# A change to a kernel

A Trainium2 kernel in Tile. Each change is traced through the code before it is run; then its result is given, and at the end why.

## The inputs

From the reference program:

~~~python
D_MODEL = 2048
BATCH = 1
SEQ = 256
DEPTH = 1
HEAD_DIM = 128
N_HEADS_DSA = 8
N_HEADS_MOBA = 8
KV_LATENT = 256
IDX_HEADS = 16
IDX_DIM = 64
DSA_TOPK_MAX = 256
MOBA_BLOCK = 256
MOBA_TOPK_MAX = 3
N_MEM = 256
N_HEADS_MEM = 4
D_FF = -(-8 * D_MODEL // (3 * 256)) * 256
ATTN_Q_BLOCK = 128
MOBA_Q_BLOCK = 64
DSA_WIDTH = N_HEADS_DSA * HEAD_DIM
MOBA_WIDTH = N_HEADS_MOBA * HEAD_DIM
MEM_WIDTH = N_HEADS_MEM * HEAD_DIM
SPLIT_SIZES = (DSA_WIDTH, KV_LATENT, IDX_HEADS * IDX_DIM, IDX_DIM, IDX_HEADS,
               MOBA_WIDTH, MOBA_WIDTH, MOBA_WIDTH, D_MODEL, D_MODEL)
IN_WIDTH = sum(SPLIT_SIZES)
ALPHA = (2.0 * DEPTH) ** 0.25
BETA = (8.0 * DEPTH) ** -0.25
LN_EPS = 1e-5
kernel_name = 'hybrid_dsa_moba_gated_deepnorm'
_drawn_inputs = setup_inputs
def setup_inputs(seed: int = 0) -> dict:
    key = jax.random.key(seed)
    ks = jax.random.split(key, 20)
    f32 = jnp.float32
    def nrm(k, shape, scale):
        return jax.random.normal(k, shape, f32) * scale
    v_off = sum(SPLIT_SIZES[:7])
    col_scale = jnp.ones((IN_WIDTH,), f32).at[v_off:v_off + MOBA_WIDTH].set(BETA)
    kv_scale = jnp.ones((2 * MEM_WIDTH,), f32).at[MEM_WIDTH:].set(BETA)
    return {
        'x': nrm(ks[0], (BATCH, SEQ, D_MODEL), 1.0),
        'mem': nrm(ks[1], (BATCH, N_MEM, D_MODEL), 1.0),
        'w_in': nrm(ks[2], (DEPTH, D_MODEL, IN_WIDTH), D_MODEL ** -0.5) * col_scale,
        'b_gate': nrm(ks[3], (DEPTH, 2, D_MODEL), 0.02),
        'kv_norm_g': 1.0 + nrm(ks[4], (DEPTH, KV_LATENT), 0.02),
        'idx_k_norm_g': 1.0 + nrm(ks[5], (DEPTH, IDX_DIM), 0.02),
        'idx_k_norm_b': nrm(ks[6], (DEPTH, IDX_DIM), 0.02),
        'w_uk': nrm(ks[7], (DEPTH, N_HEADS_DSA, HEAD_DIM, KV_LATENT), HEAD_DIM ** -0.5),
        'w_uv': nrm(ks[8], (DEPTH, N_HEADS_DSA, KV_LATENT, HEAD_DIM), BETA * KV_LATENT ** -0.5),
        'w_o_dsa': nrm(ks[9], (DEPTH, DSA_WIDTH, D_MODEL), BETA * DSA_WIDTH ** -0.5),
        'w_o_moba': nrm(ks[10], (DEPTH, MOBA_WIDTH, D_MODEL), BETA * MOBA_WIDTH ** -0.5),
        'w_out': nrm(ks[11], (DEPTH, D_MODEL, D_MODEL), BETA * D_MODEL ** -0.5),
        'w_q_mem': nrm(ks[12], (DEPTH, D_MODEL, MEM_WIDTH), D_MODEL ** -0.5),
        'w_kv_mem': nrm(ks[13], (DEPTH, D_MODEL, 2 * MEM_WIDTH), D_MODEL ** -0.5) * kv_scale,
        'w_o_mem': nrm(ks[14], (DEPTH, MEM_WIDTH, D_MODEL), BETA * MEM_WIDTH ** -0.5),
        'w_ffn_in': nrm(ks[15], (DEPTH, D_MODEL, 2 * D_FF), BETA * D_MODEL ** -0.5),
        'w_ffn_out': nrm(ks[16], (DEPTH, D_FF, D_MODEL), BETA * D_FF ** -0.5),
        'ln_g': 1.0 + nrm(ks[17], (DEPTH, 3, D_MODEL), 0.02),
        'ln_b': nrm(ks[18], (DEPTH, 3, D_MODEL), 0.02),
    }
def setup_inputs(seed=0):
    import zlib
    import numpy as np
    out = dict(_drawn_inputs(seed))
    spreads = {}
    factors = {'b_gate': 8.0, 'kv_norm_g': 8.0, 'idx_k_norm_g': 8.0, 'idx_k_norm_b': 8.0}
    for name, (base, spread) in spreads.items():
        noise = np.random.default_rng([zlib.crc32(name.encode()), seed]).standard_normal(out[name].shape)
        drawn = base * np.exp(spread * noise) if base else spread * noise
        out[name] = __import__('jax').numpy.asarray(drawn.astype(out[name].dtype))
    for name, factor in factors.items():
        out[name] = (out[name] * factor).astype(out[name].dtype)
    return out
~~~

## The kernel

This version passes the check below.

~~~python
from contextlib import ExitStack
import numpy as np
import concourse.bass as bass
import concourse.tile as tile
from concourse import mybir
from concourse._compat import with_exitstack
from concourse.masks import make_identity
F32 = mybir.dt.float32
F32R = mybir.dt.float32r
AF = mybir.ActivationFunctionType
ALU = mybir.AluOpType
AX = mybir.AxisListType
P = 128
S = 256
NT = S // P
D = 2048
ND = D // P
HD = 128
NH = 8
LAT = 256
IH = 16
IDIM = 64
TOPK = min(256, S // 4)
NMH = 4
DFF = 5632
C_QD, C_KV, C_QI = 0, 1024, 1280
C_KI, C_QM, C_KM, C_VM = 2304, 2384, 3408, 4432
C_GA, C_GB = 5456, 7504
ALPHA = float(2.0 ** 0.25)
EPS = 1e-5
SCALE = float(HD ** -0.5)
BIG = 1e30
TAKEN = -3e38
KC = 2
NTURN = 2
W = 512
class Side:
    def __init__(self):
        self.queue = []
    def add(self, gen):
        self.queue.append(gen)
    def step(self, n=1):
        while n > 0 and self.queue:
            try:
                next(self.queue[0])
                n -= 1
            except StopIteration:
                self.queue.pop(0)
    def finish(self):
        while self.queue:
            self.step(1)
@with_exitstack
def trunk(ctx: ExitStack, tc: tile.TileContext, a, out: bass.AP):
    nc = tc.nc
    const = ctx.enter_context(tc.tile_pool(name="const", bufs=1))
    big = ctx.enter_context(tc.tile_pool(name="big", bufs=16))
    stream = ctx.enter_context(tc.tile_pool(name="stream", bufs=3))
    work = ctx.enter_context(tc.tile_pool(name="work", bufs=2))
    acc = ctx.enter_context(tc.tile_pool(name="acc", bufs=4, space=bass.MemoryType.PSUM))
    aux = ctx.enter_context(tc.tile_pool(name="aux", bufs=4, space=bass.MemoryType.PSUM))
    dram = ctx.enter_context(tc.tile_pool(name="dram", bufs=4, space=bass.MemoryType.DRAM))
    side = Side()
    last = [None]
    later = []
    def flush():
        for g in list(later):
            try:
                next(g)
            except StopIteration:
                later.remove(g)
    count = [0]
    def nm(s):
        count[0] += 1
        return f"{s}_{count[0]}"
    def b8(dtype=F32R):
        return big.tile([P, D], dtype, tag="b8", name=nm("b8"))
    def ps_aux(dtype=F32):
        return aux.tile([P, W], dtype, tag="aux", name=nm("aux"))
    def ps_acc():
        return acc.tile([P, W], F32, tag="acc", name=nm("acc"))
    def stage(dtype=F32):
        return work.tile([P, W], dtype, tag="stage", name=nm("stage"), bufs=4)
    def f(ap):
        return ap.bitcast(F32)
    class Quad:
        def __init__(self, k=4, t=256):
            self.t = b8()
            self.mixed = False
            self.hi = self.t[:, :1024].rearrange("p (k t) -> p k t", k=k)
            self.lo = self.t[:, 1024:].rearrange("p (k t) -> p k t", k=k)
    def split(hi, lo, src, eng=None):
        nc.scalar.activation(hi, src, AF.Copy)
        (eng or nc.vector).tensor_tensor(lo, src, f(hi), op=ALU.subtract)
    ident = const.tile([P, P], F32, name="ident")
    make_identity(nc, ident)
    identr = const.tile([P, P], F32R, name="identr")
    nc.vector.tensor_copy(identr, ident)
    mhalf = const.tile([P, 1], F32, name="mhalf")
    nc.gpsimd.memset(mhalf, -0.5)
    dist, dsel = [], []
    for tt in range(NT):
        k = P * (tt + 1)
        di = const.tile([P, k], F32, name=f"dist{tt}")
        nc.gpsimd.iota(di, pattern=[[-1, k]], base=tt * P, channel_multiplier=1,
                       allow_small_or_imprecise_dtypes=True)
        nc.gpsimd.affine_select(out=di, in_=di, pattern=[[-1, k]], compare_op=ALU.is_ge, fill=BIG,
                                base=tt * P, channel_multiplier=1)
        dist.append(di)
        dsel.append(const.tile([P, k], F32, name=f"dsel{tt}"))
    def row_of(src, n, name):
        t = const.tile([P, n], F32, name=name)
        nc.sync.dma_start(t, src.partition_broadcast(P))
        return t
    def bias_chunk(src):
        t = work.tile([P, W], F32, tag="bias", name=nm("bias"), bufs=3)
        nc.sync.dma_start(t, src.partition_broadcast(P))
        return t
    def rstd(dst, var, scale):
        nc.gpsimd.tensor_scalar(dst, var, scale, EPS, op0=ALU.mult, op1=ALU.add)
        nc.gpsimd.tensor_tensor(dst, dst, mhalf, op=ALU.pow)
    def to_quad(q, tt, src):
        p = ps_aux()
        for i in range(4):
            nc.tensor.transpose(p[:, i * P:(i + 1) * P], src[:, i * P:(i + 1) * P], ident)
        sl = slice(tt * P, (tt + 1) * P)
        pv = p.rearrange("p (k t) -> p k t", k=4)
        split(q.hi[:, :, sl], q.lo[:, :, sl], pv)
    def later_quad(q, tt, src):
        to_quad(q, tt, src)
        yield
    def turn(q, src, mixed=True, step=4):
        q.mixed = mixed
        t = work.tile([P, S // 32, P], F32, tag="turn", name=nm("turn"), bufs=NTURN)
        for i in range(4):
            nc.sync.dma_start(t[32 * i:32 * i + 32], src[:, i * P:(i + 1) * P].rearrange("(t i) c -> i t c", i=32))
        yield
        tr = work.tile([P, 4, S], F32, tag="tr", name=nm("tr"))
        v = t.rearrange("p t (j k) -> p k t j", k=4) if mixed else t.rearrange("p t (k j) -> p k t j", k=4)
        for k in range(0, 4, step):
            ks = slice(k, k + step)
            for i in range(k, k + step):
                nc.vector.transpose(tr[:, i, :], v[:, i])
            nc.scalar.activation(q.hi[:, ks, :], tr[:, ks, :], AF.Copy)
            yield
            nc.vector.tensor_tensor(q.lo[:, ks, :], tr[:, ks, :], f(q.hi[:, ks, :]), op=ALU.subtract)
    def spill():
        return dram.tile([S, W], F32, tag="spill", name=nm("spill"))
    def keep(d, tt, src):
        nc.sync.dma_start(d[tt * P:(tt + 1) * P, :], src)
    def chunk_in(pieces, c, n, held=False, mixed=False, fine=None, eng=None):
        raw = stream.tile([P, KC, W], F32, tag="raw", name=nm("raw"), bufs=4)
        at = 0
        for w in pieces:
            m = w.shape[1]
            if mixed:
                g = c * KC // 4
                rows = w[g * W:(g + 1) * W, :].rearrange("(p k) n -> p k n", k=4)[:, c * KC % 4:c * KC % 4 + KC, :]
            else:
                rows = w[c * KC * P:(c + 1) * KC * P, :].rearrange("(k p) n -> p k n", p=P)
            for k in ([slice(i, i + 1) for i in range(KC)] if fine else [slice(0, KC)]):
                last[0] = nc.sync.dma_start(raw[:, k, at:at + m], rows[:, k, :])
                if fine:
                    next(fine, None)
            at += m
        t = b8() if held else stream.tile([P, D], F32R, tag="hl", name=nm("hl"))
        hi, lo = [t[:, i * KC * W:(i + 1) * KC * W].rearrange("p (k n) -> p k n", k=KC) for i in range(2)]
        for k in ([slice(i, i + 1) for i in range(KC)] if fine else [slice(0, KC)]):
            split(hi[:, k, :n], lo[:, k, :n], raw[:, k, :n], eng)
        return hi, lo
    def chunk_mm(o, act, tt, c, kts, n, w):
        hi, lo = w
        sl = slice(tt * P, (tt + 1) * P)
        for kk in range(KC):
            k = c * KC + kk
            q = act[k // 4]
            xh, xl = q.hi[:, k % 4, sl], q.lo[:, k % 4, sl]
            nc.tensor.matmul(o[:, :n], xh, hi[:, kk, :n], start=k == 0, stop=False)
            nc.tensor.matmul(o[:, :n], xh, lo[:, kk, :n], start=False, stop=False)
            nc.tensor.matmul(o[:, :n], xl, hi[:, kk, :n], start=False, stop=k == kts - 1)
    def product(act, pieces, steps=1, before=None, first=None, seq=0, stream_seq=0, done=None):
        n = sum(w.shape[1] for w in pieces)
        kts = pieces[0].shape[0] // P
        nchunk = kts // KC
        out = [ps_acc() for _ in range(NT)]
        for c in range(nchunk - seq):
            w = chunk_in(pieces, c, n, mixed=act[c * KC // 4].mixed, fine=first if c == 0 else None)
            if first is not None and c == 0:
                for _ in first:
                    pass
            if before is not None:
                before(c)
            for tt in range(NT):
                chunk_mm(out[tt], act, tt, c, kts, n, w)
            flush()
            side.step(steps)
        if seq:
            ws = []
            for i, c in enumerate(range(nchunk - seq, nchunk)):
                ws.append(chunk_in(pieces, c, n, held=i >= stream_seq, mixed=act[c * KC // 4].mixed, eng=nc.gpsimd if i % 4 == 2 else None))
                chunk_mm(out[0], act, 0, c, kts, n, ws[-1])
                side.step(steps)
            done(0, out[0])
            for i, c in enumerate(range(nchunk - seq, nchunk)):
                chunk_mm(out[1], act, 1, c, kts, n, ws[i])
                side.step(steps)
            done(1, out[1])
        elif done is not None:
            for tt in range(NT):
                done(tt, out[tt])
        return out
    def mm3(o, lh, ll, rh, rl, start, stop):
        nc.tensor.matmul(o, lh, rh, start=start, stop=False)
        nc.tensor.matmul(o, lh, rl, start=False, stop=False)
        nc.tensor.matmul(o, ll, rh, start=False, stop=stop)
    x, mem = a["x"][0], a["mem"][0]
    w_in = a["w_in"][0]
    xT = [Quad() for _ in range(4)]
    def load_x(c):
        if c % 2 and c < 6:
            j = (c + 1) // 2
            for _ in turn(xT[j], x[:, j * W:(j + 1) * W]):
                pass
    def first_x():
        raw = stream.tile([P, NT, W], F32, tag="raw", name=nm("raw"), bufs=4)
        for tt in range(NT):
            nc.sync.dma_start(raw[:, tt, :], x[tt * P:(tt + 1) * P, :W])
            yield
            to_quad(xT[0], tt, raw[:, tt, :])
    x0 = first_x()
    next(x0)
    qi = []
    for g in range(2):
        ps = product(xT, [w_in[:, C_QI + g * W:C_QI + (g + 1) * W]], before=load_x if g == 0 else None, first=x0 if g == 0 else None)
        t = b8().rearrange("p (h t) -> p h t", h=8)
        for tt in range(NT):
            sl = slice(tt * P, (tt + 1) * P)
            qs = work.tile([P, 8, 2, IDIM], F32R, tag="tr", name=nm("tr"))
            pv = ps[tt].rearrange("p (h d) -> p h d", h=8)
            split(qs[:, :, 0, :], qs[:, :, 1, :], pv)
            for i in range(2):
                p = ps_aux(F32R)
                for j in range(4):
                    nc.tensor.transpose(p[:, j * P:(j + 1) * P],
                                        qs[:, i * 4 + j, :, :].rearrange("p a b -> p (a b)"), identr)
                pt = f(p).rearrange("p (h t) -> p h t", h=4)
                nc.scalar.activation(t[:, i * 4:i * 4 + 4, sl], pt, AF.Copy)
        qi.append(t)
    kvg = row_of(a["kv_norm_g"][0], LAT, "kvg")
    kig = row_of(a["idx_k_norm_g"][0], IDIM, "kig")
    kib = row_of(a["idx_k_norm_b"][0], IDIM, "kib")
    widx = const.tile([P, NT, IH], F32, name="widx")
    ckv = [stage()[:, :LAT] for _ in range(NT)]
    ckT = const.tile([P, 2, 2, S], F32R, name="ckT")
    kiA = const.tile([P, S], F32R, name="kiA")
    kiB = const.tile([P, S], F32R, name="kiB")
    ukT, uv = [], []
    def latent_weights():
        raw = b8(F32)
        nc.sync.dma_start(raw.rearrange("p (h c) -> p h c", h=NH), a["w_uk"][0].rearrange("h d c -> d h c"))
        rawv = b8(F32)
        for cc in range(2):
            nc.sync.dma_start(rawv[:, cc * 1024:(cc + 1) * 1024].rearrange("p (h d) -> p h d", h=NH),
                              a["w_uv"][0][:, cc * P:(cc + 1) * P, :].rearrange("h c d -> c h d"))
        yield
        for cc in range(2):
            q = b8()
            for g in range(2):
                p = ps_aux()
                for i in range(4):
                    h = g * 4 + i
                    nc.tensor.transpose(p[:, i * P:(i + 1) * P],
                                        raw[:, h * LAT + cc * P:h * LAT + (cc + 1) * P], ident)
                split(q[:, g * W:(g + 1) * W], q[:, 1024 + g * W:1024 + (g + 1) * W], p)
                yield
            ukT.append(q)
        for cc in range(2):
            q = b8()
            split(q[:, :1024], q[:, 1024:], rawv[:, cc * 1024:(cc + 1) * 1024])
            uv.append(q)
            yield
    side.add(latent_weights())
    ps = product(xT, [w_in[:, C_KV:C_QI], w_in[:, C_KI:C_QM]])
    for tt in range(NT):
        sl = slice(tt * P, (tt + 1) * P)
        p = ps[tt]
        junk = stage()
        ssq = work.tile([P, 1], F32, tag="ssq", name=nm("ssq"))
        nc.scalar.activation(junk[:, :LAT], p[:, :LAT], AF.Square, accum_out=ssq)
        r = work.tile([P, 1], F32, tag="rst", name=nm("rst"))
        rstd(r, ssq, 1.0 / LAT)
        nc.vector.scalar_tensor_tensor(ckv[tt], p[:, :LAT], r, kvg, op0=ALU.mult, op1=ALU.mult)
        st = work.tile([P, 6], F32, tag="st1", name=nm("st1"))
        mv = work.tile([P, 2], F32, tag="mv1", name=nm("mv1"))
        nc.vector.bn_stats(st, p[:, LAT:LAT + IDIM])
        nc.vector.bn_aggr(mv, st)
        r2 = work.tile([P, 1], F32, tag="rst2", name=nm("rst2"))
        rstd(r2, mv[:, 1:2], 1.0)
        kn = work.tile([P, IDIM], F32, tag="kn", name=nm("kn"))
        nc.vector.tensor_scalar(kn, p[:, LAT:LAT + IDIM], mv[:, 0:1], r2, op0=ALU.subtract, op1=ALU.mult)
        nc.vector.tensor_tensor(kn, kn, kig, op=ALU.mult)
        nc.vector.tensor_tensor(kn, kn, kib, op=ALU.add)
        nc.scalar.activation(widx[:, tt, :], p[:, LAT + IDIM:LAT + IDIM + IH], AF.Copy, scale=float(IH ** -0.5))
        ks = work.tile([P, 2, 2, IDIM], F32R, tag="ks", name=nm("ks"), bufs=1)
        nc.vector.tensor_copy(ks[:, 0, 0, :], kn)
        nc.vector.tensor_tensor(ks[:, 0, 1, :], kn, f(ks[:, 0, 0, :]), op=ALU.subtract)
        nc.vector.tensor_copy(ks[:, 1, 1, :], f(ks[:, 0, 0, :]))
        nc.vector.tensor_copy(ks[:, 1, 0, :], f(ks[:, 0, 1, :]))
        pk = ps_aux(F32R)
        for i in range(2):
            nc.tensor.transpose(pk[:, i * P:(i + 1) * P], ks[:, i, :, :].rearrange("p a b -> p (a b)"), identr)
        nc.vector.tensor_copy(kiA[:, sl], f(pk[:, 0:P]))
        nc.vector.tensor_copy(kiB[:, sl], f(pk[:, P:2 * P]))
        pc = ps_aux()
        for cc in range(2):
            nc.tensor.transpose(pc[:, cc * P:(cc + 1) * P], ckv[tt][:, cc * P:(cc + 1) * P], ident)
        split(ckT[:, 0, :, sl], ckT[:, 1, :, sl], pc[:, :2 * P].rearrange("p (c t) -> p c t", c=2))
    khT, vh = [], []
    def latent_heads():
        for g in range(2):
            q = Quad()
            for i in range(2):
                p = ps_aux()
                for j in range(2):
                    h = g * 4 + i * 2 + j
                    for cc in range(2):
                        w = ukT[cc]
                        mm3(p[:, j * S:(j + 1) * S], w[:, h * P:(h + 1) * P], w[:, 1024 + h * P:1024 + (h + 1) * P],
                            ckT[:, 0, cc, :], ckT[:, 1, cc, :], cc == 0, cc == 1)
                pv = p.rearrange("p (k t) -> p k t", k=2)
                split(q.hi[:, 2 * i:2 * i + 2, :], q.lo[:, 2 * i:2 * i + 2, :], pv)
                yield
            khT.append(q)
        for g in range(2):
            q = Quad(k=2)
            for kt in range(NT):
                sl = slice(kt * P, (kt + 1) * P)
                p = ps_aux()
                for cc in range(2):
                    w = uv[cc]
                    mm3(p, ckT[:, 0, cc, sl], ckT[:, 1, cc, sl], w[:, g * W:(g + 1) * W],
                        w[:, 1024 + g * W:1024 + (g + 1) * W], cc == 0, cc == 1)
                split(q.hi[:, kt, :], q.lo[:, kt, :], p)
                yield
            vh.append(q)
    side.add(latent_heads())
    def heads(act, col, wsrc, steps=1, near=False):
        ps = product(act, [wsrc[:, col:col + W]], steps)
        q = Quad()
        d = None if near else spill()
        for tt in range(NT):
            s = stage()
            if near:
                nc.scalar.activation(s, ps[tt], AF.Copy)
                later.append(later_quad(q, tt, s))
            else:
                nc.scalar.activation(s.rearrange("p (a h j) -> p a h j", a=4, h=4),
                                     ps[tt].rearrange("p (h a j) -> p a h j", a=4, h=4), AF.Copy)
                keep(d, tt, s)
        if not near:
            later.append(turn(q, d, False))
        return q
    def attention(q, kT, v, bias, slopes, oT, causal):
        width = 384 if causal else 512
        PT = [b8()[:, :4 * width].rearrange("p (h t) -> p h t", h=4) for _ in range(2)]
        ss = []
        for tt in range(NT):
            sl = slice(tt * P, (tt + 1) * P)
            nk = P * (tt + 1) if causal else S
            per = W // nk
            s = work.tile([P, 4, S], F32, tag="s", name=nm("s"))[:, :, :nk]
            mx = work.tile([P, 4], F32, tag="mx", name=nm("mx"), bufs=4)
            sm = work.tile([P, 4], F32, tag="sm", name=nm("sm"), bufs=4)
            ss.append((s, mx, sm, nk))
            for b in range(4 // per):
                p = ps_aux()
                for j in range(per):
                    h = b * per + j
                    mm3(p[:, j * nk:(j + 1) * nk], q.hi[:, h, sl], q.lo[:, h, sl],
                        kT.hi[:, h, :nk], kT.lo[:, h, :nk], True, True)
                if bias is not None:
                    for j in range(per):
                        h = b * per + j
                        nc.vector.scalar_tensor_tensor(s[:, h, :], bias[tt], -slopes[h] / SCALE,
                                                       p[:, j * nk:(j + 1) * nk], op0=ALU.mult, op1=ALU.add)
                else:
                    nc.scalar.activation(s[:, b * per:(b + 1) * per, :],
                                         p.rearrange("p (h k) -> p h k", h=per), AF.Copy)
                yield
        for s, mx, sm, nk in ss:
            nc.vector.tensor_reduce(mx, s, axis=AX.X, op=ALU.max)
            nc.gpsimd.tensor_scalar(mx, mx, -SCALE, None, op0=ALU.mult)
        yield
        for s, mx, sm, nk in ss:
            for h in range(4):
                nc.scalar.activation(s[:, h, :], s[:, h, :], AF.Exp, bias=mx[:, h:h + 1], scale=SCALE,
                                     accum_out=sm[:, h:h + 1])
            nc.vector.reciprocal(sm, sm)
            yield
            for h in range(4):
                nc.vector.tensor_scalar(s[:, h, :], s[:, h, :], sm[:, h:h + 1], None, op0=ALU.mult)
        yield
        yield
        for tt, (s, mx, sm, nk) in enumerate(ss):
            nkt = nk // P
            for b in range(nkt):
                p = ps_aux()
                hs = 4 // nkt
                for j in range(hs):
                    for kt in range(nkt):
                        o = (j * nkt + kt) * P
                        nc.tensor.transpose(p[:, o:o + P], s[:, b * hs + j, kt * P:(kt + 1) * P], ident)
                if causal:
                    at = 0 if tt == 0 else P
                    pv = p.rearrange("p (h t) -> p h t", h=hs)
                    dst = [x[:, b * hs:(b + 1) * hs, at:at + nk] for x in PT]
                    split(dst[0], dst[1], pv)
                else:
                    for kt in range(nkt):
                        pv = p.rearrange("p (h k t) -> p h k t", h=hs, k=nkt)[:, :, kt, :]
                        dst = [x[:, b * hs:(b + 1) * hs, kt * S + tt * P:kt * S + (tt + 1) * P] for x in PT]
                        split(dst[0], dst[1], pv)
                yield
        while not v:
            yield
        v = v[0]
        for b in range(2):
            p = ps_aux()
            for j in range(2):
                h = b * 2 + j
                o = p[:, j * S:(j + 1) * S]
                hs = slice(h * HD, (h + 1) * HD)
                vv = [(v.hi[:, kt, hs], v.lo[:, kt, hs]) for kt in range(NT)]
                mm3(o, vv[0][0], vv[0][1], PT[0][:, h, 0:S], PT[1][:, h, 0:S], True, False)
                if causal:
                    mm3(o[:, P:], vv[1][0], vv[1][1], PT[0][:, h, S:], PT[1][:, h, S:], False, True)
                else:
                    mm3(o, vv[1][0], vv[1][1], PT[0][:, h, S:], PT[1][:, h, S:], False, True)
            split(oT.hi[:, 2 * b:2 * b + 2, :], oT.lo[:, 2 * b:2 * b + 2, :], p.rearrange("p (h t) -> p h t", h=2))
            yield
    SLOPES = [2.0 ** (-8.0 * (i + 1) / NH) for i in range(NH)]
    qd = [None, None]
    oTa = [None, None]
    def dsa():
        for tt in range(NT):
            nk = P * (tt + 1)
            per = W // nk
            sl = slice(tt * P, (tt + 1) * P)
            sc = work.tile([P, S], F32, tag="score", name=nm("score"), bufs=1)[:, :nk]
            for b in range(IH // per):
                p = ps_aux()
                for j in range(per):
                    h = b * per + j
                    lhsT = qi[h // 8][:, h % 8, sl]
                    o = p[:, j * nk:(j + 1) * nk]
                    nc.tensor.matmul(o, lhsT, kiA[:, :nk], start=True, stop=False)
                    nc.tensor.matmul(o, lhsT, kiB[:, :nk], start=False, stop=True)
                r = stage()
                nc.scalar.activation(r, p, AF.Relu, scale=float(IDIM ** -0.5))
                for j in range(per):
                    h = b * per + j
                    w = widx[:, tt, h:h + 1]
                    rj = r[:, j * nk:(j + 1) * nk]
                    if h == 0:
                        nc.vector.tensor_scalar(sc, rj, w, None, op0=ALU.mult)
                    else:
                        nc.vector.scalar_tensor_tensor(sc, rj, w, sc, op0=ALU.mult, op1=ALU.add)
                yield
            nc.gpsimd.affine_select(out=sc, in_=sc, pattern=[[-1, nk]], compare_op=ALU.is_ge, fill=-BIG,
                                    base=tt * P, channel_multiplier=1)
            m8 = work.tile([P, 8], F32, tag="m8", name=nm("m8"))
            for _ in range(TOPK // 8):
                nc.vector.max(m8, sc)
                nc.vector.match_replace(sc, m8, sc, TAKEN)
                yield
            nc.vector.tensor_scalar(sc, sc, -2e38, BIG, op0=ALU.is_gt, op1=ALU.mult)
            nc.vector.tensor_tensor(dsel[tt], sc, dist[tt], op=ALU.max)
            yield
        for g in range(2):
            oTa[g] = Quad()
            yield from attention(qd[g], khT[g], [vh[g]], dsel, SLOPES[4 * g:4 * g + 4], oTa[g], True)
    for g in range(2):
        qd[g] = heads(xT, C_QD + g * W, w_in)
    side.finish()
    side.add(dsa())
    ma = [b8(F32) for _ in range(NT)]
    for j in range(4):
        bias = bias_chunk(a["b_gate"][0][0, j * W:(j + 1) * W])
        ps = product(xT, [w_in[:, C_GA + j * W:C_GA + (j + 1) * W]], 2)
        for tt in range(NT):
            nc.vector.tensor_tensor(ma[tt][:, j * W:(j + 1) * W], ps[tt], bias, op=ALU.add)
    oTb = [None, None]
    def moba(g, q, k, v):
        oTb[g] = Quad()
        yield from attention(q, k, [v], dist, SLOPES[4 * g:4 * g + 4], oTb[g], True)
    def values(act, col, wsrc, steps=1):
        ps = product(act, [wsrc[:, col:col + W]], steps)
        q = Quad(k=2)
        for tt in range(NT):
            split(q.hi[:, tt, :], q.lo[:, tt, :], ps[tt])
        return q
    for g in range(2):
        qm = heads(xT, C_QM + g * W, w_in, 2)
        km = heads(xT, C_KM + g * W, w_in, 2)
        vm = values(xT, C_VM + g * W, w_in, 2)
        side.add(moba(g, qm, km, vm))
        if g == 0:
            pass
    while oTa[1] is None or any(gen.__name__ == "dsa" for gen in side.queue):
        side.step(1)
    for tt in range(NT):
        nc.scalar.activation(ma[tt], ma[tt], AF.Sigmoid)
    for j in range(4):
        cs = slice(j * W, (j + 1) * W)
        ps = product(oTa, [a["w_o_dsa"][0][:, cs]], 2)
        for tt in range(NT):
            nc.vector.tensor_tensor(ma[tt][:, cs], ma[tt][:, cs], ps[tt], op=ALU.mult)
    mT = []
    for j in range(4):
        cs = slice(j * W, (j + 1) * W)
        bias = bias_chunk(a["b_gate"][0][1, cs])
        pg = product(xT, [w_in[:, C_GB + j * W:C_GB + (j + 1) * W]], 2)
        gb = []
        for tt in range(NT):
            g = stage()
            nc.vector.tensor_tensor(g, pg[tt], bias, op=ALU.add)
            gb.append(g)
        side.finish()
        for g in gb:
            nc.scalar.activation(g, g, AF.Sigmoid)
        ps = product(oTb, [a["w_o_moba"][0][:, cs]], 2)
        q = Quad()
        d = spill()
        for tt in range(NT):
            g = gb[tt]
            nc.vector.tensor_tensor(g, g, ps[tt], op=ALU.mult)
            nc.vector.tensor_tensor(g, g, ma[tt][:, cs], op=ALU.add)
            keep(d, tt, g)
        later.append(turn(q, d))
        q.mixed = True
        mT.append(q)
    tok = []
    def load_row(dst, src):
        for i in range(2):
            cs = slice(i * D // 2, (i + 1) * D // 2)
            with tc.issue_after(last[0].ins):
                nc.sync.dma_start(dst[:, cs], src[:, cs])
            yield
            yield
    def load_tok():
        for tt in range(NT):
            tok.append(b8(F32))
            yield from load_row(tok[tt], x[tt * P:(tt + 1) * P, :])
    class Norm:
        def __init__(self, i):
            self.i = i
            self.rows = []
            self.stats = [work.tile([P, 4, 6], F32, tag="lnst", name=nm("lnst")) for _ in range(NT)]
            self.quads = None
        def load(self):
            for src in (a["ln_g"], a["ln_b"]):
                self.rows.append(b8(F32))
                yield from load_row(self.rows[-1], src[0][self.i].partition_broadcast(P))
        def add(self, tt, j, p):
            cs = slice(j * W, (j + 1) * W)
            nc.vector.scalar_tensor_tensor(tok[tt][:, cs], tok[tt][:, cs], ALPHA, p, op0=ALU.mult, op1=ALU.add)
            nc.vector.bn_stats(self.stats[tt][:, j, :], tok[tt][:, cs])
        def scales(self, tt):
            mv = work.tile([P, 2], F32, tag="lnmv", name=nm("lnmv"))
            nc.vector.bn_aggr(mv, self.stats[tt])
            r = work.tile([P, 1], F32, tag="lnr", name=nm("lnr"))
            rstd(r, mv[:, 1:2], 1.0)
            m = work.tile([P, 1], F32, tag="lnm", name=nm("lnm"))
            nc.vector.tensor_scalar(m, mv[:, 0:1], r, -1.0, op0=ALU.mult, op1=ALU.mult)
            return r, m
        def block(self, tt, j, sc):
            cs = slice(j * W, (j + 1) * W)
            t = tok[tt][:, cs]
            nc.scalar.activation(t, t, AF.Identity, bias=sc[1], scale=sc[0])
            nc.vector.tensor_tensor(t, t, self.rows[0][:, cs], op=ALU.mult)
            eng = nc.vector if self.i > 0 and j % 2 else nc.gpsimd
            eng.tensor_tensor(t, t, self.rows[1][:, cs], op=ALU.add)
        def run(self, tts, lag):
            if self.quads is None:
                self.quads = [Quad() for _ in range(4)]
            sc = {tt: self.scales(tt) for tt in tts}
            todo = [(tt, j) for j in range(4) for tt in tts]
            for i in range(len(todo) + lag):
                if i < len(todo):
                    tt, j = todo[i]
                    self.block(tt, j, sc[tt])
                if i >= lag:
                    tt, j = todo[i - lag]
                    to_quad(self.quads[j], tt, tok[tt][:, j * W:(j + 1) * W])
                yield
        def finish(self, tt):
            mv = work.tile([P, 2], F32, tag="lnmv", name=nm("lnmv"))
            nc.vector.bn_aggr(mv, self.stats[tt])
            r = work.tile([P, 1], F32, tag="lnr", name=nm("lnr"))
            rstd(r, mv[:, 1:2], 1.0)
            m = work.tile([P, 1], F32, tag="lnm", name=nm("lnm"))
            nc.vector.tensor_scalar(m, mv[:, 0:1], r, -1.0, op0=ALU.mult, op1=ALU.mult)
            for j in range(4):
                cs = slice(j * W, (j + 1) * W)
                t = tok[tt][:, cs]
                if j == 0:
                    nc.vector.tensor_scalar(t, t, mv[:, 0:1], r, op0=ALU.subtract, op1=ALU.mult)
                else:
                    nc.scalar.activation(t, t, AF.Identity, bias=m, scale=r)
            for j in range(4):
                cs = slice(j * W, (j + 1) * W)
                t = tok[tt][:, cs]
                nc.vector.tensor_tensor(t, t, self.rows[0][:, cs], op=ALU.mult)
                eng = nc.vector if j % 2 else nc.gpsimd
                eng.tensor_tensor(t, t, self.rows[1][:, cs], op=ALU.add)
                nc.sync.dma_start(out[0, tt * P:(tt + 1) * P, cs], t)
    mem_quads = []
    def load_mem():
        for j in range(4):
            q = Quad()
            with tc.issue_after(last[0].ins):
                g = turn(q, mem[:, j * W:(j + 1) * W])
                next(g)
            mem_quads.append(q)
            yield
            for _ in g:
                yield
            yield
    n1 = Norm(0)
    side.add(load_tok())
    side.add(n1.load())
    for j in range(4):
        cs = slice(j * W, (j + 1) * W)
        ps = product(mT, [a["w_out"][0][:, cs]])
        for tt in range(NT):
            n1.add(tt, j, ps[tt])
        if j == 1:
            side.add(load_mem())
    side.finish()
    w_kv = a["w_kv_mem"][0]
    side.add(n1.run(range(NT), 6))
    side.step(2)
    kc = heads(mem_quads, 0, w_kv, 2)
    side.finish()
    x1T = n1.quads
    n2 = Norm(1)
    side.add(n2.load())
    qc = heads(x1T, 0, a["w_q_mem"][0], near=True)
    oTc = Quad()
    vcs = []
    side.add(attention(qc, kc, vcs, None, None, oTc, False))
    vcs.append(values(mem_quads, NMH * HD, w_kv, 2))
    wo = a["w_o_mem"][0]
    ws = {}
    def wo_chunk(j, c):
        if (j, c) not in ws:
            ws[j, c] = chunk_in([wo[:, j * W:(j + 1) * W]], c, W, held=True, eng=nc.gpsimd if c else None)
        return ws[j, c]
    for i in range(2):
        wo_chunk(i // 2, i % 2)
    side.finish()
    for tt in range(NT):
        for j in range(4):
            p = ps_acc()
            kts = NMH * HD // P
            for c in range(kts // KC):
                chunk_mm(p, [oTc], tt, c, kts, W, wo_chunk(j, c))
            n2.add(tt, j, p)
            side.step(2)
        side.finish()
        side.add(n2.run([tt], 4))
        side.step(1)
    x2T = n2.quads
    hT = []
    wf = a["w_ffn_in"][0]
    for j in range(DFF // W):
        gs = []
        def gate(tt, p):
            g = stage()
            nc.scalar.activation(g, p, AF.Silu)
            gs.append(g)
        if j == 0:
            product(x2T, [wf[:, j * W:(j + 1) * W]], seq=8, stream_seq=3, done=gate)
            side.finish()
        else:
            product(x2T, [wf[:, j * W:(j + 1) * W]], done=gate)
        pu = product(x2T, [wf[:, DFF + j * W:DFF + (j + 1) * W]])
        q = Quad()
        d = spill()
        for tt in range(NT):
            nc.vector.tensor_tensor(gs[tt], gs[tt], pu[tt], op=ALU.mult)
            keep(d, tt, gs[tt])
        later.append(turn(q, d))
        q.mixed = True
        hT.append(q)
    n3 = Norm(2)
    side.add(n3.load())
    for j in range(4):
        def finish(tt, p):
            n3.add(tt, j, p)
            if j == 3:
                n3.finish(tt)
        product(hT, [a["w_ffn_out"][0][:, j * W:(j + 1) * W]], seq=8 if j == 3 else 0, stream_seq=3, done=finish)
_INS = ["x", "mem", "w_in", "b_gate", "kv_norm_g", "idx_k_norm_g", "idx_k_norm_b", "w_uk", "w_uv", "w_o_dsa",
        "w_o_moba", "w_out", "w_q_mem", "w_kv_mem", "w_o_mem", "w_ffn_in", "w_ffn_out", "ln_g", "ln_b"]
def program(shapes):
    import concourse.bacc as bacc
    nc = bacc.Bacc("TRN2", target_bir_lowering=False, num_devices=1, dynamic_dma_scratch_size=2048)
    a = {n: nc.dram_tensor(f"in_{n}", s, F32, kind="ExternalInput").ap() for n, s in shapes.items()}
    out = nc.dram_tensor("out_0", (1, S, D), F32, kind="ExternalOutput").ap()
    with tile.TileContext(nc, schedule_with_timeline_sim=True) as tc:
        trunk(tc, a, out)
    return nc
def kernel(**inputs):
    from concourse.bass_utils import run_bass_kernel_spmd
    arrays = {n: np.ascontiguousarray(inputs[n]) for n in _INS}
    nc = program({n: v.shape for n, v in arrays.items()})
    r = run_bass_kernel_spmd(nc, [{f"in_{n}": v for n, v in arrays.items()}], core_ids=[0])
    return r.results[0]["out_0"]
~~~

## The check

Each version is built for the chip and then run in the instruction-level simulator with its race detector on. The run must end, and the outputs must be finite and agree with the reference within bounds. A version can fail by a data race, a semaphore race, a deadlock, NaN or inf, wrong values, a read of memory that it has not written, or a refusal by the build. The simulator fills memory that was never written with NaN and refuses most reads of bytes that still belong to an earlier tile. Tile gives a tile its slot at its first write; tiles of one tag take their slots in the order in which the code first writes them, while other ready work may be reordered; a deadlock over slots is found when the kernel is built.

## Change 1, to the kernel above

~~~diff
--- before.py
+++ after.py
@@ -53,7 +53,7 @@
 def trunk(ctx: ExitStack, tc: tile.TileContext, a, out: bass.AP):
     nc = tc.nc
     const = ctx.enter_context(tc.tile_pool(name="const", bufs=1))
-    big = ctx.enter_context(tc.tile_pool(name="big", bufs=16))
+    big = ctx.enter_context(tc.tile_pool(name="big", bufs=14))
     stream = ctx.enter_context(tc.tile_pool(name="stream", bufs=3))
     work = ctx.enter_context(tc.tile_pool(name="work", bufs=2))
     acc = ctx.enter_context(tc.tile_pool(name="acc", bufs=4, space=bass.MemoryType.PSUM))
@@ -148,7 +148,7 @@
     def keep(d, tt, src):
         nc.sync.dma_start(d[tt * P:(tt + 1) * P, :], src)
     def chunk_in(pieces, c, n, held=False, mixed=False, fine=None, eng=None):
-        raw = stream.tile([P, KC, W], F32, tag="raw", name=nm("raw"), bufs=4)
+        raw = stream.tile([P, KC, W], F32, tag="raw", name=nm("raw"), bufs=5)
         at = 0
         for w in pieces:
             m = w.shape[1]
@@ -162,7 +162,7 @@
                 if fine:
                     next(fine, None)
             at += m
-        t = b8() if held else stream.tile([P, D], F32R, tag="hl", name=nm("hl"))
+        t = b8() if held else stream.tile([P, D], F32R, tag="hl", name=nm("hl"), bufs=4)
         hi, lo = [t[:, i * KC * W:(i + 1) * KC * W].rearrange("p (k n) -> p k n", k=KC) for i in range(2)]
         for k in ([slice(i, i + 1) for i in range(KC)] if fine else [slice(0, KC)]):
             split(hi[:, k, :n], lo[:, k, :n], raw[:, k, :n], eng)
@@ -221,15 +221,43 @@
             for _ in turn(xT[j], x[:, j * W:(j + 1) * W]):
                 pass
     def first_x():
-        raw = stream.tile([P, NT, W], F32, tag="raw", name=nm("raw"), bufs=4)
+        raw = stream.tile([P, NT, W], F32, tag="raw", name=nm("raw"), bufs=5)
         for tt in range(NT):
             nc.sync.dma_start(raw[:, tt, :], x[tt * P:(tt + 1) * P, :W])
             yield
             to_quad(xT[0], tt, raw[:, tt, :])
     x0 = first_x()
     next(x0)
+    ukT, uv = [], []
+    def latent_weights():
+        raw = b8(F32)
+        rows = a["w_uk"][0].rearrange("h d c -> (h d) c")
+        for i in range(4):
+            nc.sync.dma_start(raw[32 * i:32 * i + 32].rearrange("p (t c) -> p t c", c=LAT // 4),
+                              rows[:, i * LAT // 4:(i + 1) * LAT // 4].rearrange("(t i) c -> i t c", i=32))
+        rawv = b8(F32)
+        for cc in range(2):
+            nc.sync.dma_start(rawv[:, cc * 1024:(cc + 1) * 1024].rearrange("p (h d) -> p h d", h=NH),
+                              a["w_uv"][0].rearrange("h (c k) d -> k c h d", k=2)[cc])
+        yield
+        for cc in range(2):
+            q = b8()
+            tr = work.tile([P, 4, S], F32, tag="tr", name=nm("tr")).rearrange("p k t -> p (k t)")
+            v = raw.rearrange("p (t j k) -> p k t j", k=2, j=32)[:, cc]
+            for g in range(4):
+                nc.vector.transpose(tr[:, g * S:(g + 1) * S], v[:, g * 8:(g + 1) * 8])
+            split(q[:, :1024], q[:, 1024:], tr)
+            ukT.append(q)
+            yield
+        for cc in range(2):
+            q = b8()
+            split(q[:, :1024], q[:, 1024:], rawv[:, cc * 1024:(cc + 1) * 1024])
+            uv.append(q)
+            yield
     qi = []
     for g in range(2):
+        if g == 1:
+            side.add(latent_weights())
         ps = product(xT, [w_in[:, C_QI + g * W:C_QI + (g + 1) * W]], before=load_x if g == 0 else None, first=x0 if g == 0 else None)
         t = b8().rearrange("p (h t) -> p h t", h=8)
         for tt in range(NT):
@@ -253,32 +281,6 @@
     ckT = const.tile([P, 2, 2, S], F32R, name="ckT")
     kiA = const.tile([P, S], F32R, name="kiA")
     kiB = const.tile([P, S], F32R, name="kiB")
-    ukT, uv = [], []
-    def latent_weights():
-        raw = b8(F32)
-        nc.sync.dma_start(raw.rearrange("p (h c) -> p h c", h=NH), a["w_uk"][0].rearrange("h d c -> d h c"))
-        rawv = b8(F32)
-        for cc in range(2):
-            nc.sync.dma_start(rawv[:, cc * 1024:(cc + 1) * 1024].rearrange("p (h d) -> p h d", h=NH),
-                              a["w_uv"][0][:, cc * P:(cc + 1) * P, :].rearrange("h c d -> c h d"))
-        yield
-        for cc in range(2):
-            q = b8()
-            for g in range(2):
-                p = ps_aux()
-                for i in range(4):
-                    h = g * 4 + i
-                    nc.tensor.transpose(p[:, i * P:(i + 1) * P],
-                                        raw[:, h * LAT + cc * P:h * LAT + (cc + 1) * P], ident)
-                split(q[:, g * W:(g + 1) * W], q[:, 1024 + g * W:1024 + (g + 1) * W], p)
-                yield
-            ukT.append(q)
-        for cc in range(2):
-            q = b8()
-            split(q[:, :1024], q[:, 1024:], rawv[:, cc * 1024:(cc + 1) * 1024])
-            uv.append(q)
-            yield
-    side.add(latent_weights())
     ps = product(xT, [w_in[:, C_KV:C_QI], w_in[:, C_KI:C_QM]])
     for tt in range(NT):
         sl = slice(tt * P, (tt + 1) * P)
@@ -312,7 +314,7 @@
         nc.vector.tensor_copy(kiB[:, sl], f(pk[:, P:2 * P]))
         pc = ps_aux()
         for cc in range(2):
-            nc.tensor.transpose(pc[:, cc * P:(cc + 1) * P], ckv[tt][:, cc * P:(cc + 1) * P], ident)
+            nc.tensor.transpose(pc[:, cc * P:(cc + 1) * P], ckv[tt].rearrange("p (c k) -> p k c", k=2)[:, cc], ident)
         split(ckT[:, 0, :, sl], ckT[:, 1, :, sl], pc[:, :2 * P].rearrange("p (c t) -> p c t", c=2))
     khT, vh = [], []
     def latent_heads():
@@ -653,7 +655,7 @@
     ws = {}
     def wo_chunk(j, c):
         if (j, c) not in ws:
-            ws[j, c] = chunk_in([wo[:, j * W:(j + 1) * W]], c, W, held=True, eng=nc.gpsimd if c else None)
+            ws[j, c] = chunk_in([wo[:, j * W:(j + 1) * W]], c, W, held=True)
         return ws[j, c]
     for i in range(2):
         wo_chunk(i // 2, i % 2)
~~~

### Trace

**Step 1. The diff in order.**
- Pool `big` (tag `b8`, SBUF): 16 slots become 14.
- Tag `raw` in `chunk_in` and `first_x`: 4 slots become 5.
- Tag `hl`: 3 slots become 4.
- `latent_weights` moves ahead of the `qi` loop and is queued at g == 1. The `w_uk` load becomes four DMAs of 32 partitions, and PE transposes become `nc.vector.transpose` into a tile of tag `tr`. The `w_uv` load takes rows by parity.
- The old definition and its `side.add` are removed.
- The PE transpose of `ckv` reads a step-2 view.
- `wo_chunk` drops `eng=nc.gpsimd if c else None`.

**Step 2. Space.** A `b8` tile is 2048 x 4 = 8 KiB per partition, `raw` is 2 x 512 x 4 = 4 KiB, `hl` 8 KiB. The change is -16 + 4 + 8 = -4 KiB, so SBUF use falls below that of the passing code.

**Step 3. Do the new w_uk views give the right latent order?** `rows` is [1024, 256]. Block i takes columns 64i..64i+63, with row = 32t + i', t = 0..31. The destination `raw[32i:32i+32]` splits into (t 32, c 64), 2048 elements. The view `"p (t j k) -> p k t j"` with j=32, k=2 gives [P, 32, 32] for a fixed cc. For g=0 the input is [P, 8, 32] and the output [P, 256], the same form as in `turn`. The Trainium skill says the DVE transposes independent 32x32 blocks: partition 32i+i' and element (t, j) go to partition 32i+j and column 32t+i'. The latent there is 64i+2j+cc = 2p+cc, and the column is h*128+d. For g=3 the t range is 24..31 and the columns are 768..1023, so `tr` is fully written before `split` reads it.

**Step 4. Do the other latent operands agree?** `"h (c k) d -> k c h d"` indexed by cc puts latent 2p+cc on partition p. `ckv[tt].rearrange("p (c k) -> p k c", k=2)[:, cc]` picks columns 2c+cc, so after the transpose partition p holds latent 2p+cc. All three operands use one permutation. The source is SBUF with a step of 8 bytes along the free dimension, dim 0 stays the partition, and the output is PSUM. Values are unaffected. `kvg` is applied to `ckv` before this, in the natural order.

**Step 5. Names and timing of the moved generator.** `ukT, uv` are defined before the loop. At g == 1 the product takes 8 side steps. The generator yields 1 + 2 + 2 = 5 times, so both lists are filled before `latent_heads` is queued. Tag `tr` has 2 slots, and each `tr` tile ends its life in the following `split`; the `qs` tiles use the same tag only after the product. `raw` and `rawv` are written by DMA before the first yield, and Tile adds the waits. This closes.

**Step 6. Live `b8` tiles, early part.** A tile keeps its slot until its last accessor, and first writes follow the code's order. So the number whose last use is still ahead must never exceed 14.
- g == 1: xT 4, qi 1, raw, rawv, ukT 2, uv 2 = 11 at most.
- `latent_heads` makes 8 yields in the 8 chunks of the qd[0] product. With ukT dead, the end holds xT 4, qi 2, uv 2, khT 2, vh 2 = 12.
- First `C_GA` product: side runs 16 steps, while `qi` is needed until step 13 + 8 = 21. When `ma` is first written, the live set is xT 4, qi 2, khT 2, vh 2, qd 2, ma 2 = 14. It fits with none spare.

**Step 7. Middle part.** `dsa` takes 30 + 26 = 56 steps, inside the 64 of the gate products. Its attention drops q and k before PT is written, staying at 13 or below. The moba part reaches xT 4, ma 2, oTa 2, oTb 1, PT 2, vm 1, oTb[1] = 13. After w_out: tok 2, rows 2, mem 4, x1T 4 = 12. In the qc product: x1T 4, tok 2, mem 4, kc 1, n2 rows 2 = 13.

**Step 8. Held w_o_mem chunks.** At tt=0 all eight (j, c) chunks become held: tok 2, rows 2, oTc 1, ws 8 = 13. `n2.run([0], 4)` first writes a quad at i=4, in the side steps after j=1 of tt=1, when four chunks are dead. That is 10. It fits. Dropping the GpSimd engine for c=1 only moves an SBUF subtraction to VectorE.

**Step 9. The FFN's first trip.** `seq=8, stream_seq=3` makes three chunks of tag `hl` and five held. Live: at most x2T 4, tok 2, n2 rows 2, held 5 = 13. The three streamed chunks sit in 4 `hl` slots until `chunk_mm(out[1], ...)`. It fits.

**Step 10. Does the FFN loop hold more than 14?** The loop is `for j in range(DFF // W)` = 5632 / 512 = 11 trips. Each makes one `q = Quad()`, with `later.append(turn(q, d))` and `hT.append(q)`. The turn's second `next` writes `q.hi` first, at chunk 1 of the next trip's first product.
- Throughout the loop x2T's four quads are needed, since every trip calls `product(x2T, ...)` twice.
- `tok` holds two `b8(F32)` tiles, read later by `n3.add` through `scalar_tensor_tensor(tok...)`.
- No hT quad is read by a matmul before `product(hT, ...)`, after the loop.

Trip j=1 writes hT[0]: 4 + 2 + 1 = 7. Trip j=5 writes hT[4]: 11. Trip j=8 writes hT[7]: 4 + 2 + 8 = 14, full. Trip j=9 wants a slot for hT[8]: 15.

**Step 11. Can anything free a slot at j=9?** x2T is released only after j=10's `pu` product. That product and j=9's need `acc` and `stage` tiles whose order comes later, but could they run ahead of hT[8]'s write? The j=10 trip also issues hT[9]'s turn during its first product. Take the most generous reordering: the matmuls on x2T do not depend on hT[8] by data. However `turn` tiles (2), `tr` (2) and `stage` (4) carry their own slots. Trips 9 and 10 need `acc`, `stage`, `turn`, `tr` and `spill` tiles beyond the streams. So a pure data argument does not by itself close a cycle if the scheduler may issue them ahead.

**Step 12. Correction to the reach of step 11.** The blocked write of hT[8] is `nc.scalar.activation(q.hi...)`, preceded by VectorE transposes into `tr`. Loading and splitting weights also uses ScalarE, and `tr` and `turn` tiles stay held. How far ready work may pass a write that waits for a slot is the builder's matter and is not printed. The passing code's demand at j=10 is 4 + 2 + 10 = 16, exactly its old `bufs=16`, so that pool was sized by this loop in code order. In code order, 14 leaves hT[8] waiting on releases that only later instructions make, a slot cycle.

**Step 13. Weighing.** The layout change is consistent, space shrinks, and the earlier peaks stop at 14. The FFN loop needs 15 and then 16 slots where 14 exist, with every holder read later in the code. Escape would need about two whole trips of matmuls to pass the blocked write. The forecast is that the build finds a deadlock over `b8` slots, first at hT[8].

Verdict before the run: it deadlocks (chance of passing: 13 in 100).

### Result

The version passed the check.

## Why change 1 passed

A near version deadlocked:

~~~text
DeadlockException: Deadlock detected!
Tile b8_1359_9390 (needed by I-9446, InstActivation from kernel.py::143) is waiting for a slot of tag 'b8' of pool 'big' (bufs=13); all of that tag's slots are held by b8_1023_7006, b8_1065_7304, b8_1107_7602, b8_1149_7900, b8_1191_8198, b8_1233_8496, b8_1275_8794, b8_1317_9092, b8_1368_9422, b8_667_4559, b8_677_4637, b8_939_6410, b8_981_6708.
Tile hl_1462_10180 (needed by I-10181, InstActivation from kernel.py::92) is waiting for a slot of tag 'hl' of pool 'stream' (bufs=4); all of that tag's slots are held by hl_1410_9760, hl_1412_9777, hl_1456_10140, hl_1458_10157.
[cut]
~~~

From that version to this one (the hunks that bear on the fault; 6 others are left out):

~~~diff
--- before.py
+++ after.py
@@ -54,5 +54,5 @@
     nc = tc.nc
     const = ctx.enter_context(tc.tile_pool(name="const", bufs=1))
-    big = ctx.enter_context(tc.tile_pool(name="big", bufs=13))
+    big = ctx.enter_context(tc.tile_pool(name="big", bufs=14))
     stream = ctx.enter_context(tc.tile_pool(name="stream", bufs=3))
     work = ctx.enter_context(tc.tile_pool(name="work", bufs=2))
~~~

The riskiest place is the change from 16 to `bufs=14`, at the first `w_ffn_out` product. Its unavoidable peak is exactly 14: `tok` 2, `n3.rows[0]` 1 and 11 `hT` quads. `n3.load()` writes its first row in the side step at chunk 0. The last `turn` writes hT[10] only at the flush of chunk 1. No `hT` quad can be released before the j=3 product.

The near message shows this state. Ten holders from b8_939 to b8_1317 are 42 apart, one FFN trip each, and the waiter b8_1359 is the eleventh. b8_667 and b8_677 fit `tok`, and b8_1368 fits the first row (roles inferred from the numbering). With 13 slots hT[10] has none. j=0 cannot finish without it, and the `hl` wait likely follows. `bufs=14` supplies the slot.

None of x2T's four quads is among those holders, so the last x2T products had run by then. Ready work passed the blocked `q.hi` writes, whose data can wait in `tr` (2), `turn` (2) and `spill`.

`rows[1]` would be a fifteenth tile, but it is needed only in `n3.finish` and can wait for hT[0]'s release at j=3. The deciding rule, slots at first write with other ready work reordered, comes from the check's text.

On a chip. No chip run of this version is shown, and a pass in the simulator leaves that open.

The trace in hindsight. Step 12 went wrong: "In code order, 14 leaves hT[8] waiting on releases that only later instructions make, a slot cycle". It turned a code-order count into a cycle, although the check states that "other ready work may be reordered".

With 14 slots, hT[0] to hT[7] fit beside x2T and `tok`, and two quads, hT[8] and hT[9], must wait for x2T's release. hT[10] is computed from the last x2T product, so it never has to wait for that release. The transposes in `turn` write `tr` and need no `b8` slot. Both can wait in `tr`, so their `turn` tiles are freed; the products of trips 9 and 10 need none of those tiles and can release x2T. Step 12's claim that the `turn` tiles stay held is therefore false. Step 6's rule that the code-order count "must never exceed 14" is false for the same reason. Step 11 had listed these buffers without following them.

No step counted the pool after the loop, where reordering frees nothing: 2 + 1 + 11 = 14. `side.add(n3.load())` and the late flush show that peak. Step 12's 16 is the code-order maximum, not the minimum the pool needs.

To carry over. When a Tile pool is shrunk, separate tiles that ready work can release past a blocked first write from tiles whose last readers need the blocked tile itself. The second set, with any tile whose last reader waits for work held behind the blocked first write (a later tile of the same tag, for one), gives the hard slot minimum, and side loads queued just after a loop belong in it when the code first writes them before the blocked tile and their last readers need that tile too.
